# A change to a kernel

A Trainium2 kernel in raw Bass. Each change is traced through the code before it is run; then its result is given, and at the end why.

## The inputs

From the reference program:

~~~python
D_MODEL = 1024
BATCH = 1
SEQ = 512
DEPTH = 1
SC_WIDTH = 512
SC_GROUPS = 4
SC_KERNEL = 3
DN_HEADS = 8
DN_DK = 64
DN_DV = 64
DN_KEY = DN_HEADS * DN_DK
DN_VAL = DN_HEADS * DN_DV
DN_CONV = 4
DN_CHUNK = 64
PEER_HEADS = 8
PEER_NKEYS = 128
PEER_EXPERTS = PEER_NKEYS * PEER_NKEYS
PEER_QDIM = 256
PEER_HALF = PEER_QDIM // 2
PEER_TOPK = 16
PEER_BLOCK = 128
NORM_EPS = 1e-6
IN_SIZES = (SC_WIDTH, SC_WIDTH, SC_WIDTH, DN_KEY, DN_KEY, DN_VAL, DN_VAL,
            DN_HEADS, DN_HEADS, D_MODEL, D_MODEL)
IN_COLS = 3 * SC_WIDTH + 2 * DN_KEY + 2 * DN_VAL + 2 * DN_HEADS + 2 * D_MODEL
kernel_name = "hybrid_conv_deltanet_peer_block"
_drawn_inputs = setup_inputs
def setup_inputs(seed: int = 0) -> dict:
    key = jax.random.key(seed)
    ks = jax.random.split(key, 24)
    D = D_MODEL
    nrm = jax.random.normal
    f32 = jnp.float32
    dt = jnp.exp(jax.random.uniform(ks[9], (DEPTH, DN_HEADS), f32,
                                    np.log(1e-3).astype(np.float32), np.log(1e-1).astype(np.float32)))
    return {
        "x": nrm(ks[0], (BATCH, SEQ, D), f32),
        "c": nrm(ks[1], (BATCH, D), f32),
        "w_ada": nrm(ks[2], (DEPTH, D, 6 * D), f32) * (0.5 * D ** -0.5),
        "b_ada": nrm(ks[3], (DEPTH, 6 * D), f32) * 0.01,
        "norm_pre_mix": 1.0 + 0.05 * nrm(ks[4], (DEPTH, D), f32),
        "norm_post_mix": 1.0 + 0.05 * nrm(ks[5], (DEPTH, D), f32),
        "w_in_mix": nrm(ks[6], (DEPTH, D, IN_COLS), f32) * D ** -0.5,
        "sc_conv_w": nrm(ks[7], (DEPTH, SC_KERNEL, SC_WIDTH), f32) * SC_KERNEL ** -0.5,
        "dn_conv_w": nrm(ks[8], (DEPTH, DN_CONV, 2 * DN_KEY + DN_VAL), f32) * DN_CONV ** -0.5,
        "dn_a_log": jnp.log(jax.random.uniform(ks[10], (DEPTH, DN_HEADS), f32, 1.0, 16.0)),
        "dn_dt_bias": dt + jnp.log(-jnp.expm1(-dt)),
        "dn_out_norm": 1.0 + 0.05 * nrm(ks[11], (DEPTH, DN_DV), f32),
        "w_sc_out": nrm(ks[12], (DEPTH, SC_WIDTH, D), f32) * SC_WIDTH ** -0.5,
        "w_dn_out": nrm(ks[13], (DEPTH, DN_VAL, D), f32) * DN_VAL ** -0.5,
        "w_mix_out": nrm(ks[14], (DEPTH, D, D), f32) * D ** -0.5,
        "norm_pre_ffn": 1.0 + 0.05 * nrm(ks[15], (DEPTH, D), f32),
        "norm_post_ffn": 1.0 + 0.05 * nrm(ks[16], (DEPTH, D), f32),
        "peer_w_q": nrm(ks[17], (DEPTH, D, PEER_HEADS * PEER_QDIM), f32) * D ** -0.5,
        "peer_sub_keys": nrm(ks[18], (DEPTH, PEER_HEADS, 2, PEER_NKEYS, PEER_HALF), f32) * PEER_HALF ** -0.5,
        "peer_u": nrm(ks[19], (PEER_EXPERTS, D), f32) * D ** -0.5,
        "peer_v": nrm(ks[20], (PEER_EXPERTS, D), f32) * (PEER_HEADS * PEER_TOPK) ** -0.5,
    }
def setup_inputs(seed=0):
    import zlib
    import numpy as np
    out = dict(_drawn_inputs(seed))
    spreads = {}
    factors = {'norm_post_ffn': 4.041}
    for name, (base, spread) in spreads.items():
        noise = np.random.default_rng([zlib.crc32(name.encode()), seed]).standard_normal(out[name].shape)
        drawn = base * np.exp(spread * noise) if base else spread * noise
        out[name] = __import__('jax').numpy.asarray(drawn.astype(out[name].dtype))
    for name, factor in factors.items():
        out[name] = (out[name] * factor).astype(out[name].dtype)
    return out
~~~

## The kernel

This version passes the check below. Parts that the changes do not touch are left out, as marked.

~~~python
from contextlib import ExitStack
import numpy as np
import concourse.bass as bass
from concourse import mybir
F32 = mybir.dt.float32
F32R = mybir.dt.float32r
U32 = mybir.dt.uint32
ALU = mybir.AluOpType
ACT = mybir.ActivationFunctionType
AX = mybir.AxisListType
P = 128
T = 512
D = 1024
TT = T // P
KT = D // P
H, DK = 8, 64
HJ = H // 2
CH = 64
# ... lines 19 to 21 left out
N_SC, N_QKV, N_Z = 12, 12, 4
N_PROJ = N_SC + N_QKV + N_Z
NEG = -1e30
PH, TOPK, NKEYS = 8, 16, 128
AB = 32 + H
WRING = 4
# ... lines 28 to 33 left out
G = 4
# ... lines 35 to 53 left out
class Steps:
    def __init__(self, sem, names, base=0):
        self.sem, self.base, self.at = sem, base, {n: i + 1 for i, n in enumerate(names)}
        assert len(self.at) == len(names)
        self.names, self.n = names, 0
    def after(self, name, it=0, back=0):
        value = self.base + self.at[name] - back * len(self.names)
        assert value > 0 or (back and not isinstance(it, int)), (name, value)
        return self.sem, it * len(self.names) + value
    def step(self, name):
        assert self.names[self.n % len(self.names)] == name, (name, self.names[self.n % len(self.names)])
        self.n += 1
        return self.sem, 1
def constants():
# ... lines 68 to 82 left out
    wide = np.concatenate([v.astype(np.float32) for v in parts.values()], axis=1)
# ... lines 84 to 89 left out
    small = np.concatenate([a.reshape(H, -1).astype(np.float32) for a in (sel_head, sel_pair, carry)], 1)
    return widths, np.ascontiguousarray(wide), np.ascontiguousarray(small)
def program(nc, a, out, spill, acts):
    widths = constants()[0]
    starts = {n: sum(list(widths.values())[:i]) for i, n in enumerate(widths)}
    with ExitStack() as top:
        def sb(ctx, name, shape, dt=F32):
            return ctx.enter_context(nc.sbuf_tensor(name, shape, dt))
        def sem(ctx, name):
            return ctx.enter_context(nc.semaphore(name))
        bank = [top.enter_context(nc.psum_tensor(f"bank{i}", [P, 512], F32)) for i in range(6)]
        bank_pair = top.enter_context(nc.psum_tensor("bank_pair", [P, D], F32))
        bank += [bank_pair[:, 512 * n:512 * n + 512] for n in range(2)]
        cst = sb(top, "cst", [P, sum(widths.values())])
        C = {n: cst[:, at:at + widths[n]] for n, at in starts.items()}
        eps = sb(top, "eps", [P, 1])
        mod = sb(top, "mod", [P, MOD])
        norms = sb(top, "norms", [P, 4, KT])
        x_tok = sb(top, "x_tok", [P, TT, D])
        stat = sb(top, "stat", [P, 4, TT])
        row_ffn = sb(top, "row_ffn", [P, D])
        h_hi = sb(top, "h_hi", [P, KT, T], F32R)
        h_lo = sb(top, "h_lo", [P, KT, T], F32R)
# ... lines 113 to 122 stand in the diff
                env["sel_head"] = small[:, 0:4 * P].rearrange("h (n m) -> h n m", n=H)
                env["sel_pair"] = small[:, 4 * P:8 * P].rearrange("h (n m) -> h n m", n=HJ)
                env["carry"] = small[:, 8 * P:8 * P + T]
                env["decay_rows"] = sb(delta, "decay_rows", [H, 3, T])
                env["decay_cols"] = sb(delta, "decay_cols", [P, 3, TT, H])
                env["e_kd"] = sb(delta, "e_kd", [P, TT, H])
                env["e_g"] = sb(delta, "e_g", [P, TT, H])
                env["be_g"] = sb(delta, "be_g", [P, TT, H])
                env["neg_sel"] = sb(delta, "neg_sel", [H, H])
                env["dt_bias"] = sb(delta, "dt_bias", [H, 1])
# ... lines 133 to 144 stand in the diff
        with ExitStack() as late:
            env["own_act"] = sb(late, "own_act", [P, NS])
            env["own_rows"] = own_rows = sb(late, "own_rows", [P, R, D])
            env["row_landed"] = row_landed = [sem(late, f"row_landed{i}") for i in range(R)]
            env["row_used"] = row_used = sem(late, "row_used")
            tables = (a["u_rows"].rearrange("a b d -> (a b) d"), a["peer_v"].rearrange("a b d -> (a b) d"))
            def fetch(pool, n):
                if n >= R:
                    pool.wait_ge(row_used, n - R + 1)
# ... lines 154 to 160 stand in the diff
            with ExitStack() as pick:
                env["idxT"] = sb(pick, "idxT", [P, 2, TD])
# ... lines 163 to 166 left out
def project_stage(nc, a, env):
    g = env
    bank, C, mod, norms, stat, eps = g["bank"], g["C"], g["mod"], g["norms"], g["stat"], g["eps"]
    x_tok, h_hi, h_lo, qkvT, zT = (g[n] for n in ("x_tok", "h_hi", "h_lo", "qkvT", "zT"))
    rows, cols, e_kd, e_g, be_g, neg_sel = (g[n] for n in ("decay_rows", "decay_cols", "e_kd", "e_g", "be_g", "neg_sel"))
    sel_head, carry = g["sel_head"], g["carry"]
    wring, w_hi, w_lo = g["wring"], g["w_hi"], g["w_lo"]
# ... lines 174 to 180 stand in the diff
    N_HERE = N_QKV + N_Z
    with ExitStack() as ctx:
        ada = sb(ctx, "ada", [P, AR, D])
# ... lines 184 to 210 stand in the diff
        xT_ps, proj_ps, ss_ps, ab_ps = bank[0:NB], bank[0:4], bank[4], bank[5]
        spread_ps = (bank[5], bank[4])
        with nc.Block() as block:
            @block.sync
            def _(sp):
                def ada_load(n):
                    if n >= AR:
                        sp.wait_ge(ada_used, n - AR + 1)
                    sp.dma_start(ada[:, n % AR], a["w_ada"][ADA[n]]).then_inc(s_ada[n % AR], 16)
                sp.dma_start(c_in[:], a["c_row"]).then_inc(s_c, 16)
# ... lines 221 to 227 stand in the diff
                    sp.dma_start(wring[:, n], a["w_proj"][n]).then_inc(s_w[n], 16)
                n_ada = NA1
                for n in range(WRING, N_HERE + WRING):
# ... lines 231 to 233 left out
                    sp.wait_ge(lo_ready, n - WRING + 1)
                    sp.dma_start(wring[:, n % WRING], a["w_proj"][n]).then_inc(s_w[n % WRING], 16)
            @block.tensor
            def _(pe):
                def turn(k):
                    for t in range(TT):
                        last = nc.tensor.transpose(xT_ps[k % NB][:, t * P:(t + 1) * P], xn[:, t * D + k * P:t * D + (k + 1) * P], C["ident"])
                    last.then_inc(*E.step(f"xT{k}"))
                pe.wait_ge(s_const, 16)
                pe.wait_ge(*V.after(f"xn{TT - 1}"))
                for k in range(NB):
# ... lines 245 to 251 stand in the diff
                    if k + NB < KT:
                        turn(k + NB)
                last.then_inc(ab_done, 1)
                for n in range(N_HERE):
                    pe.wait_ge(lo_ready, n + 1)
# ... lines 257 to 273 left out
                    for m in {11: (0, 1), 12: (2, 3), 13: (4, 5), 14: (6, 7)}.get(n, ()):
# ... lines 275 to 279 left out
                        nc.tensor.matmul(spread_ps[m % 2][:], sel16[:, m * P:(m + 1) * P], nrm[:], start=True, stop=True).then_inc(spread_done, 1)
            @block.gpsimd
# ... lines 282 to 307 stand in the diff
                nc.scalar.activation(stat[:, 1, :], stat[:, 0, :], ACT.Sqrt, bias=eps[:], scale=1.0 / D).then_inc(*A.step("std"))
                def split(n):
                    act.wait_ge(s_w[n % WRING], 16 * (n // WRING) + 16)
                    nc.scalar.activation(w_hi[:, n % 2], wring[:, n % WRING], ACT.Copy).then_inc(hi_ready, 1)
                for k in range(KT):
                    if k % K2 == 0:
# ... lines 314 to 327 stand in the diff
                    nc.scalar.activation(qkvT[:, n, :], acc[:, n % 2, :], ACT.Silu).then_inc(silu_done, 1)
                    if n < 8:
# ... lines 330 to 332 left out
                        nc.scalar.activation(sq[:, n % 2, :], qkvT[:, n, :], ACT.Square).then_inc(sq_done, 1)
# ... lines 334 to 340 left out
                for n in range(N_HERE):
                    act.wait_ge(tile_done, n + 1)
                    split(n + 2)
                    if n >= N_QKV:
# ... lines 345 to 351 stand in the diff
                        act.wait_ge(*V.after("cols"))
                        nc.scalar.activation(e_kd[:], cols[:, 2], ACT.Exp).then_inc(exped, 1)
                        nc.scalar.activation(e_g[:], cols[:, 0], ACT.Exp).then_inc(exped, 1)
            @block.vector
            def _(dve):
                nc.vector.memset(eps[:], EPS).then_inc(*V.step("eps"))
                def mod_column(n):
                    m = ADA[n]
                    dve.wait_ge(s_ada[n % AR], 16 * (n // AR + 1))
                    nc.vector.scalar_tensor_tensor(ada[:, n % AR], ada[:, n % AR], 1.0, c_row[:], ALU.mult, ALU.mult,
                                                   accum_out=mod[:, m:m + 1]).then_inc(ada_used, 1)
                dve.wait_ge(*A.after("c_silu"))
# ... lines 364 to 375 stand in the diff
                    nc.vector.tensor_tensor(mod[:, sh], mod[:, sh], b_ada[:, sh], ALU.add).then_inc(*V.step(f"shift{k}"))
                    nc.vector.tensor_tensor(mod[:, sc], mod[:, sc], b_ada[:, sc], ALU.add).then_inc(*V.step(f"scale_b{k}"))
                    dve.wait_ge(*V.after(f"scale_b{k}"))
# ... lines 379 to 387 stand in the diff
                nc.vector.tensor_scalar(ga[:, 0, :], ab_ps[0:H, :], g["dt_bias"][:], None, ALU.add).then_inc(*V.step("a_bias"))
# ... lines 389 to 407 left out
                for n in range(N_QKV):
# ... lines 409 to 417 left out
                    if n == 1:
# ... lines 419 to 422 left out
                        nc.vector.tensor_tensor_scan(rows[:, 0, :], carry, ga[:, 1, :], 0.0, ALU.mult, ALU.add).then_inc(*V.step("G"))
                        dve.wait_ge(*V.after("G"))
# ... lines 425 to 431 stand in the diff
                        dve.wait_ge(cols_turned, 1)
# ... lines 433 to 442 left out
def delta_stage(nc, a, env):
    g_ = env
    bank, C, eps = g_["bank"], g_["C"], g_["eps"]
    qkvT, zT = g_["qkvT"], g_["zT"]
    rows, cols, e_kd, e_g, be_g, neg_sel = (g_[n] for n in ("decay_rows", "decay_cols", "e_kd", "e_g", "be_g", "neg_sel"))
    sel_head, sel_pair, carry = g_["sel_head"], g_["sel_pair"], g_["carry"]
    sb, sem = g_["sb"], g_["sem"]
    scT, sc_w, h_hi, h_lo = (g_[n] for n in ("scT", "sc_w", "h_hi", "h_lo"))
    wring, w_hi, w_lo = g_["wring"], g_["w_hi"], g_["w_lo"]
    s_w, hi_ready, lo_ready, tile_done = (g_[n] for n in ("w_landed", "w_hi_ready", "w_lo_ready", "tile_done"))
# ... lines 453 to 455 left out
    N0 = N_QKV + N_Z
    G2 = range(2)
    with ExitStack() as ctx:
# ... lines 459 to 504 left out
        V0 = Steps(sv, pre_v)
        V, A, E = Steps(sv, loop_v, len(pre_v)), Steps(sa, loop_a), Steps(se, loop_e)
        Q0, Q = Steps(spl, ["row"]), Steps(spl, loop_p, 1)
        def flat(t):
            return t.rearrange("p j m -> p (j m)")
        def mask(name):
            return C[name].unsqueeze(1).to_broadcast([P, HJ, CH])
# ... lines 512 to 515 left out
        RC = tuple(slice(CH * c, CH * c + CH) for c in range(2))
# ... lines 517 to 533 stand in the diff
                        act.wait_ge(sc_mul, tt)
                    nc.scalar.activation(sc_c, sc_ps, ACT.Copy).then_inc(sc_taken, 1)
                    split(3 * tt + 2)
                    act.wait_ge(*E.after("GT", tt))
                    nc.scalar.activation(flat(egT[:]), bank[3][:], ACT.Exp).then_inc(*A.step("egT"))
# ... lines 539 to 564 left out
                    split(3 * tt + 4)
            @block.gpsimd
            def _(pool):
                def by_head(at):
                    nc.gpsimd.tensor_copy(g_row[:], rows[:, 0, at])
                    return nc.gpsimd.tensor_tensor(g_heads[:], rows[:, 0, at].unsqueeze(1).to_broadcast([H, H, P]),
# ... lines 571 to 579 stand in the diff
                    nc.gpsimd.tensor_copy(qkv[:], qkvT[:, :, slice(tt * P, tt * P + P)]).then_inc(*Q.step("tile"))
                    if tt:
                        rest(3 * tt + 1)
                    for g in G2:
                        pool.wait_ge(*V.after(f"L{g}", tt))
                        nc.gpsimd.tensor_tensor(W["A", g][:], L[:], mask("neg_near"), ALU.mult).then_inc(*Q.step(f"near{g}"))
                        pool.wait_ge(*V.after(f"LT{g}", tt))
                        nc.gpsimd.tensor_tensor(W["AT", g][:], LT[:], mask("neg_nearT"), ALU.mult).then_inc(*Q.step(f"nearT{g}"))
                        nc.gpsimd.tensor_tensor(W["CT", g][:], LT[:], mask("neg_farT"), ALU.mult).then_inc(*Q.step(f"farT{g}"))
# ... lines 589 to 594 stand in the diff
                    n = N0 + m
                    if part.start == 0:
                        pe.wait_ge(lo_ready, n + 1)
# ... lines 598 to 609 left out
                for tt in range(TT):
# ... lines 611 to 619 left out
                    def by_chunk(name, n, products):
                        for j in range(HJ):
                            for r in RC:
                                lhs, rhs = products(j, r)
                                dst = bank[n][r, j * CH:(j + 1) * CH]
# ... lines 625 to 629 left out
                            nc.tensor.matmul(c4(g)[r], C["ones"][0:H, 0:CH], g_heads[:, g * HJ:g * HJ + HJ, r], start=True, stop=False)
# ... lines 631 to 714 left out
            def _(dve):
                nc.vector.memset(S[:], 0.0).then_inc(*V0.step("S0"))
                for tt in range(TT):
# ... lines 718 to 814 left out
                    nc.vector.scalar_tensor_tensor(zT[:, :, tok], b4(2), g_["out_norm"][:], zT[:, :, tok], ALU.mult, ALU.mult).then_inc(*V.step("oT"))
def merge_stage(nc, a, env):
    g_ = env
    bank, C, mod, norms, stat, eps = g_["bank"], g_["C"], g_["mod"], g_["norms"], g_["stat"], g_["eps"]
# ... lines 819 to 830 stand in the diff
        sg, part = (work[:, 2 * n:2 * n + 2, :].rearrange("p b (n t) -> p b n t", n=2) for n in range(2))
        xn = tmp = work
        m_hi = sb(ctx, "merged_hi", [P, KT, T], F32R)
        m_lo = sb(ctx, "merged_lo", [P, KT, T], F32R)
# ... lines 835 to 843 stand in the diff
        post_v = [x for t in range(TT + 1) for x in ([f"ss{t}", f"rstd{t}", f"y0_{t}", f"y1_{t}", f"x{t}"] if t < TT else [])
                  + ([f"rstd2_{t - 1}"] if t else [])]
        post_a = [x for t in range(TT + 1) for x in ([f"sq0_{t}", f"sq1_{t}", f"std{t}"] if t < TT else [])
                  + ([f"sqx{t - 1}", f"std2_{t - 1}"] if t else [])]
        sv, sa, se = (sem(ctx, f"mg_{n}") for n in ("vector", "scalar", "tensor"))
        V0, A0, E0 = Steps(sv, pre_v), Steps(sa, [f"row{n}" for n in range(4)]), Steps(se, [f"row{n}" for n in range(4)])
        V = Steps(sv, loop_v, len(pre_v) + len(loop_v))
        V2, A2 = Steps(sv, post_v, len(pre_v) + (1 + n_loop) * len(loop_v)), Steps(sa, post_a, 4)
        E2 = Steps(se, [f"y{half}_{t}" for t in range(TT) for half in range(2)], 4)
        PARTS = ((0, 0), (0, 1), (1, 0))
# ... lines 854 to 873 stand in the diff
                    for k in range(kn):
# ... lines 875 to 888 stand in the diff
                                pe.wait_ge(*V0.after("br_lo1"))
# ... lines 890 to 895 stand in the diff
                                                w[r][:, slot, 4 * half:4 * half + 4, :].rearrange("p k m -> p (k m)"),
# ... lines 897 to 944 stand in the diff
                        for half in range(2):
                            act.wait_ge(*E2.after(f"y{half}_{t}"))
                            nc.scalar.activation(tmp[:, t, half * 512:half * 512 + 512], bank[2 * t + half][:], ACT.Square,
                                                 accum_out=ss[:, t, half:half + 1]).then_inc(*A2.step(f"sq{half}_{t}"))
                        act.wait_ge(*V2.after(f"ss{t}"))
                        nc.scalar.activation(stat[:, 1, t:t + 1], stat[:, 0, t:t + 1], ACT.Sqrt, bias=eps[:], scale=1.0 / D).then_inc(*A2.step(f"std{t}"))
# ... lines 951 to 957 left out
            def _(dve):
# ... lines 959 to 965 left out
                for n, x in enumerate((scT, oT)):
                    dve.wait_ge(br_ready, n + 1)
                    nc.vector.tensor_tensor(br_lo[:, n], x[:], br_hi[:, n].bitcast(F32), ALU.subtract).then_inc(*V0.step(f"br_lo{n}"))
                dve.wait_ge(*V0.after("br_lo1"))
                dve.sem_inc(sv, len(loop_v))
                with dve.Fori(0, n_loop) as i:
                    for b in range(2):
# ... lines 973 to 979 stand in the diff
                        dve.wait_ge(*V.after(f"sum{b}", i))
                        hi = m_hi[:, bass.ds(i * 2 + b, 1), :].rearrange("p k t -> p (k t)")
                        nc.vector.tensor_copy(hi, m).then_inc(*V.step(f"hi{b}"))
                        dve.wait_ge(*V.after(f"hi{b}", i))
                        nc.vector.tensor_tensor(m_lo[:, bass.ds(i * 2 + b, 1), :].rearrange("p k t -> p (k t)"), m, hi.bitcast(F32),
                                                ALU.subtract).then_inc(*V.step(f"lo{b}"))
# ... lines 986 to 1000 left out
def retrieve_stage(nc, a, env, acts):
    g_ = env
    bank, C, mod, norms, stat, x_tok, h_hi, h_lo = (g_[n] for n in ("bank", "C", "mod", "norms", "stat", "x_tok", "h_hi", "h_lo"))
    idxT, gateT = g_["idxT"], g_["gateT"]
    h_own, own_row, own_gate, own_act, rows = g_["h_own"], g_["own_row"], g_["own_gate"], g_["own_act"], g_["own_rows"]
    row_landed, row_used, fetch = g_["row_landed"], g_["row_used"], g_["fetch"]
    sb, sem = g_["sb"], g_["sem"]
# ... lines 1008 to 1011 left out
    K2 = TOPK * TOPK
    KC = TOPK + 7 * 8 + 8
    NQ = 2 * PH
    WR, HR = G, 3
# ... lines 1016 to 1018 left out
    with ExitStack() as ctx:
        xn = rows
        h_raw = sb(ctx, "h_raw", [P, 2, T])
        scale2 = sb(ctx, "scale2", [P, KT])
        w = g_["v_tile"][:].rearrange("p n (k m) -> p n k m", k=KT)
        w_hi = sb(ctx, "piece_hi", [P, HR, KT, P], F32R)
        w_lo = sb(ctx, "piece_lo", [P, HR, KT, P], F32R)
# ... lines 1026 to 1033 left out
        ts = sb(ctx, "top", [P, TT, TOPK])
# ... lines 1035 to 1040 left out
        s_w = [sem(ctx, f"piece_landed{i}") for i in range(WR)]
# ... lines 1042 to 1045 left out
            sem(ctx, f"rt_{n}") for n in ("hi_ready", "lo_ready", "piece_done", "gelu_done", "x_turned", "h_turned", "h_ready", "q_ready", "own_scored",
                                          "own_copied", "scored", "copied", "own_exp", "exped", "turned", "own_listed"))
# ... lines 1048 to 1057 left out
        V0 = Steps(sv, pre_v)
# ... lines 1059 to 1064 left out
        with nc.Block() as block:
            @block.sync
            def _(sp):
# ... lines 1068 to 1075 left out
            def _(pe):
# ... lines 1077 to 1148 left out
            def _(act):
                def split(n):
                    act.wait_ge(s_w[n % WR], 16 * (n // WR) + 16)
                    nc.scalar.activation(w_hi[:, n % HR], w[:, n % WR], ACT.Copy).then_inc(hi_ready, 1)
# ... lines 1153 to 1178 left out
                for k in range(KT):
# ... lines 1180 to 1182 left out
                    nc.scalar.activation(h_raw[:, k % 2], bank[k][:], ACT.Identity, bias=mod[:, SH2 + k:SH2 + k + 1],
                                         scale=scale2[:, k:k + 1]).then_inc(h_ready, 1)
# ... lines 1185 to 1211 left out
            def _(pool):
                def rest(n):
                    pool.wait_ge(hi_ready, n + 1)
                    nc.gpsimd.tensor_tensor(w_lo[:, n % HR], w[:, n % WR], w_hi[:, n % HR].bitcast(F32), ALU.subtract).then_inc(lo_ready, 1)
# ... lines 1216 to 1283 left out
                    nc.vector.tensor_scalar(a_, pos[:, S], 3, None, ALU.logical_shift_right).then_inc(*V.step("shift"))
# ... lines 1285 to 1309 left out
                nc.vector.tensor_scalar(scale2[:], mod[:, SC2:SC2 + KT], 1.0, None, ALU.add).then_inc(*V0.step("scale_p"))
# ... lines 1311 to 1362 left out
def scatter_stage(nc, a, env, spill, acts):
    g_ = env
    bank, C, idxT, gateT, h_hi, h_lo = (g_[n] for n in ("bank", "C", "idxT", "gateT", "h_hi", "h_lo"))
    h_own, own_act, rows = g_["h_own"], g_["own_act"], g_["own_rows"]
    row_landed, row_used, fetch = g_["row_landed"], g_["row_used"], g_["fetch"]
    vt, ut, s_v, s_u = g_["v_tile"], g_["u_tile"], g_["v_landed"], g_["u_landed"]
    sb, sem = g_["sb"], g_["sem"]
    UT = 8
    UB, SLOTS = TB // UT, 2
    NU = UB * SLOTS
    RH = 4
    WR = 3
    NQ = 4
    with ExitStack() as ctx:
# ... lines 1377 to 1380 left out
        w_hi = sb(ctx, "u_early_hi", [P, 2, KT, P], F32R)
        w_lo = sb(ctx, "u_early_lo", [P, 2, KT, P], F32R)
        gel = sb(ctx, "gelu_early2", [P, 2, TD])
        s_w = [sem(ctx, f"u_early_landed{i}") for i in range(WR)]
        s_gel = [sem(ctx, f"gelu2_stored{i}") for i in range(2)]
        hi_ready, lo_ready, piece_done, gelu_done = (sem(ctx, f"sc_{n}") for n in ("hi_ready", "lo_ready", "piece_done", "gelu_done"))
# ... lines 1387 to 1389 left out
        V, E, A = Steps(sv, units), Steps(se, units, NU), Steps(sa, units, NU)
# ... lines 1391 to 1444 left out
                def split(i, m):
                    act.wait_ge(s_w[m % WR], i * (16 * U_ITER // WR) + (16 * (m // WR) + 16))
                    nc.scalar.activation(w_hi[:, m % 2], w[:, m % WR], ACT.Copy).then_inc(hi_ready, 1)
# ... lines 1448 to 1509 left out
    g_ = env
    bank, eps, x_tok, h_hi, h_lo, row_ffn = (g_[n] for n in ("bank", "eps", "x_tok", "h_hi", "h_lo", "row_ffn"))
    h_own, own_gate, own_act, rows = g_["h_own"], g_["own_gate"], g_["own_act"], g_["own_rows"]
    row_landed, row_used, fetch = g_["row_landed"], g_["row_used"], g_["fetch"]
    vt, ut, s_v, s_u = g_["v_tile"], g_["u_tile"], g_["v_landed"], g_["u_landed"]
    sb, sem = g_["sb"], g_["sem"]
# ... lines 1516 to 1650 left out
                def rest(dst, src, hi):
                    return nc.vector.tensor_tensor(dst, src, hi.bitcast(F32), ALU.subtract)
# ... lines 1653 to 1728 left out
    _, wide, narrow = constants()
# ... lines 1730 to 1735 left out
        "w_proj": np.concatenate([cols(w_in, qkv, 12), cols(w_in, z, 4), sc_tiles], 0),
# ... lines 1737 to 1767 left out
~~~

## The check

Each version is built for the chip and then run in the instruction-level simulator with its race detector on. The run must end, and the outputs must be finite and agree with the reference within bounds. A version can fail by a data race, a semaphore race, a deadlock, NaN or inf, wrong values, a read of memory that it has not written, or a refusal by the build. The simulator fills memory that was never written with NaN and refuses most reads of bytes that still belong to an earlier tile. The race detector takes semaphore waits and drains, with what follows from them, as order. Queue order serves between TensorE's matmuls and transposes, except in the row-tile case below; on another engine it does not order a compute instruction's write after an earlier compute instruction's read, whatever the distance. It also counts as data races, when nothing orders them, two engines on one PSUM bank and 32-partition quadrant, reads included; two matmuls from different row tiles of one tiling mode into one bank and quadrant; and two Pool instructions in which different Q7 cores both read or both write the same 16 partitions, the cores being counted from each operand's start partition. A wait on an engine's compute instruction covers its earlier compute instructions. Most reads of SBUF or PSUM bytes last written under another tensor's name are refused, padding included.

## Change 1, to the kernel above

~~~diff
--- before.py
+++ after.py
@@ -113,10 +113,17 @@
         h_own = sb(top, "h_own", [P, D])
         own_row = sb(top, "own_row", [P, PH * TOPK], U32)
         own_gate = sb(top, "own_gate", [P, PH * TOPK])
+        ring = sb(top, "weight_ring", [P, WRING, D])
         env = dict(locals())
         with ExitStack() as mix:
             env["zT"] = sb(mix, "zT", [P, HJ, T])
             env["scT"] = sb(mix, "scT", [P, HJ, T])
+            env["wring"] = ring[:].rearrange("p n (k m) -> p n k m", k=KT)
+            env["w_hi"] = sb(mix, "wring_hi", [P, 2, KT, P], F32R)
+            env["w_lo"] = sb(mix, "wring_lo", [P, 2, KT, P], F32R)
+            env["w_landed"] = [sem(mix, f"w_landed{i}") for i in range(WRING)]
+            for name in ("w_hi_ready", "w_lo_ready", "tile_done"):
+                env[name] = sem(mix, name)
             with ExitStack() as delta:
                 env["qkvT"] = sb(delta, "qkvT", [P, 12, T])
                 env["small"] = small = sb(delta, "small", [H, 8 * P + T])
@@ -133,12 +140,6 @@
                 env["a_log"] = sb(delta, "a_log", [H, 1])
                 env["out_norm"] = sb(delta, "out_norm", [P, 1])
                 env["sc_w"] = sb(delta, "sc_w", [P, HJ, 3])
-                env["wring"] = sb(delta, "wring", [P, WRING, KT, P])
-                env["w_hi"] = sb(delta, "wring_hi", [P, 2, KT, P], F32R)
-                env["w_lo"] = sb(delta, "wring_lo", [P, 2, KT, P], F32R)
-                env["w_landed"] = [sem(delta, f"w_landed{i}") for i in range(WRING)]
-                for name in ("w_hi_ready", "w_lo_ready", "tile_done"):
-                    env[name] = sem(delta, name)
                 project_stage(nc, a, env)
                 delta_stage(nc, a, env)
             merge_stage(nc, a, env)
@@ -154,7 +155,7 @@
                 pool.indirect_dma_start(own_rows[:, n % R], None, tables[n // NS],
                                         bass.IndirectOffsetOnAxis(ap=own_row[:, n % NS:n % NS + 1], axis=0)).then_inc(row_landed[n % R], 16)
             env["fetch"] = fetch
-            env["v_tile"] = sb(late, "v_tile", [P, G, D])
+            env["v_tile"] = ring
             env["u_tile"] = sb(late, "u_tile", [P, 2, KT, P])
             env["v_landed"] = [sem(late, f"v_landed{i}") for i in range(G)]
             env["u_landed"] = [sem(late, f"u_landed{i}") for i in range(2)]
@@ -174,7 +175,7 @@
     s_w, hi_ready, lo_ready, tile_done = (g[n] for n in ("w_landed", "w_hi_ready", "w_lo_ready", "tile_done"))
     c_row = g["bank_pair"]
     sb, sem = g["sb"], g["sem"]
-    AR, K2 = 6, 2
+    AR, K2 = 8, 2
     NB = 5
     ADA = [m for k in range(0, KT, K2) for m in (*range(SH1 + k, SH1 + k + K2), *range(SC1 + k, SC1 + k + K2))] + list(range(GT1, MOD))
     NA1 = 2 * KT
@@ -184,27 +185,29 @@
         w_ab = sb(ctx, "w_ab", [P, KT * AB])
         wab = sb(ctx, "wab_parts", [P, 2, KT * AB], F32R)
         wab_hi, wab_lo = wab[:, 0], wab[:, 1]
-        h_raw = sb(ctx, "h_raw1", [P, 2, T])
+        h_raw = g["scT"][:, 2:4, :]
         xn = sb(ctx, "xn", [P, TT * D])
         acc = xn[:, 0:2 * T].rearrange("p (n t) -> p n t", n=2)
         ga = xn[0:H, 2 * T:5 * T].rearrange("p (n t) -> p n t", n=3)
-        sq = sb(ctx, "square", [P, 2, T])
+        sq = g["scT"][:, 0:2, :]
         nrm = sb(ctx, "norm", [2 * H, T])
-        sel16 = sb(ctx, "sel16", [2 * H, KT * P])
+        sel16 = g["row_ffn"][0:2 * H, :]
         c_in = g["h_own"]
         b_ada = sb(ctx, "b_ada", [P, MOD])
         scale1 = sb(ctx, "scale1", [P, KT])
         dn_w = sb(ctx, "dn_w", [P, 12, 4])
         exp_a = sb(ctx, "exp_a", [H, 1])
-        s_c, s_const, s_x, s_small, s_wab = (sem(ctx, n) for n in ("c_landed", "const_landed", "x_landed", "small_landed", "wab_landed"))
+        s_c, s_const, s_small, s_wab = (sem(ctx, n) for n in ("c_landed", "const_landed", "small_landed", "wab_landed"))
+        s_x = [sem(ctx, f"x_landed{t}") for t in range(TT)]
+        h_low = sem(ctx, "h_low_ready")
         s_ada = [sem(ctx, f"ada_landed{i}") for i in range(AR)]
         (ada_used, ab_hi, ab_lo, ab_done, conv_done, silu_done, z_done, sq_done, ss_done, norm_done,
          inv_done, spread_done, unit_done, conv_chain, cols_turned, exped, last_v) = (sem(ctx, n) for n in (
              "ada_used", "ab_hi_ready", "ab_lo_ready", "ab_done", "conv_done",
              "silu_done", "z_done", "square_done", "square_sum_done", "norm_done", "norm_inverted", "norm_spread", "unit_done", "conv_chain",
              "cols_turned", "gates_exped", "p_last"))
-        V = Steps(sem(ctx, "p_vector"), ["eps", "rstd"] + [f"xn{t}" for t in range(TT)]
-                  + [x for k in range(0, KT, K2) for x in (f"shift{k}", f"scale_b{k}", f"scale_p{k}", f"scale{k}", *(f"lo{k + j}" for j in range(K2)))]
+        V = Steps(sem(ctx, "p_vector"), ["eps"] + [f"{x}0" for x in ("shift", "scale_b", "scale_p", "scale")] + ["rstd"] + [f"xn{t}" for t in range(TT)]
+                  + [f"{x}{k}" for k in range(K2, KT, K2) for x in ("shift", "scale_b", "scale_p", "scale")]
                   + ["a_bias", "a_max", "a_neg", "a_min", "b_plus", "beta", "softplus", "g", "G", "G_left", "cols", "be_g"])
         A = Steps(sem(ctx, "p_scalar"), ["c_silu"] + [f"sq{t}" for t in range(TT)] + ["std"] + [x for k in range(KT) for x in (f"h{k}", f"hi{k}")])
         E = Steps(sem(ctx, "p_tensor"), [f"xT{k}" for k in range(KT)])
@@ -221,7 +224,7 @@
                 for n in range(2 * K2):
                     ada_load(n)
                 for t in range(TT):
-                    sp.dma_start(x_tok[:, t, :], a["x"][t * P:(t + 1) * P, :]).then_inc(s_x, 16)
+                    sp.dma_start(x_tok[:, t, :], a["x"][t * P:(t + 1) * P, :]).then_inc(s_x[t], 16)
                 for n in range(2 * K2, NA1):
                     ada_load(n)
                 for n in range(WRING):
@@ -245,7 +248,7 @@
                     turn(k)
                 pe.wait_ge(ab_lo, 1)
                 for k in range(KT):
-                    pe.wait_ge(*V.after(f"lo{k}"))
+                    pe.wait_ge(h_low, k + 1)
                     c = slice(k * AB, (k + 1) * AB)
                     for n, (ww, x) in enumerate(((wab_hi, h_hi), (wab_hi, h_lo), (wab_lo, h_hi))):
                         last = nc.tensor.matmul(ab_ps[0:AB, :], ww[:, c], x[:, k, :], start=(k == 0 and n == 0), stop=(k == KT - 1 and n == 2))
@@ -282,26 +285,35 @@
             def _(pool):
                 pool.wait_ge(ab_hi, 1)
                 nc.gpsimd.tensor_tensor(wab_lo, w_ab[:], wab_hi.bitcast(F32), ALU.subtract).then_inc(ab_lo, 1)
-                for n in range(N_HERE + 2):
+                def rest(n):
                     pool.wait_ge(hi_ready, n + 1)
                     nc.gpsimd.tensor_tensor(w_lo[:, n % 2], wring[:, n % WRING], w_hi[:, n % 2].bitcast(F32), ALU.subtract).then_inc(lo_ready, 1)
+                for k in range(KT):
+                    pool.wait_ge(*A.after(f"hi{k}"))
+                    nc.gpsimd.tensor_tensor(h_lo[:, k, :], h_raw[:, k % 2], h_hi[:, k, :].bitcast(F32), ALU.subtract).then_inc(h_low, 1)
+                    if k == KT - 3:
+                        rest(0)
+                for n in range(1, N_HERE + 2):
+                    rest(n)
             @block.scalar
             def _(act):
                 act.dma_start(w_ab[:], a["w_ab"]).then_inc(s_wab, 16)
+                act.dma_start(g["cst"][:], a["wide"]).then_inc(s_const, 16)
                 small = ((b_ada[:], "b_ada"), (norms[:], "norms"), (g["small"][:], "narrow"), (g["sc_w"][:], "sc_w"),
                          (dn_w[:], "dn_w"), (g["dt_bias"][:], "dt_bias"), (g["a_log"][:], "a_log"),
-                         (g["out_norm"][:], "out_norm"), (sel16[:], "sel16"))
-                for dst, name in small:
+                         (g["out_norm"][:], "out_norm"), (sel16, "sel16"))
+                for dst, name in small[:3]:
                     act.dma_start(dst, a[name]).then_inc(s_small, 16)
-                act.dma_start(g["cst"][:], a["wide"]).then_inc(s_const, 16)
                 act.wait_ge(s_c, 16)
                 for n in range(2):
                     last = nc.scalar.activation(c_row[:, 512 * n:512 * n + 512], c_in[:, 512 * n:512 * n + 512], ACT.Silu)
                 last.then_inc(*A.step("c_silu"))
+                for dst, name in small[3:]:
+                    act.dma_start(dst, a[name]).then_inc(s_small, 16)
                 act.wait_ge(s_wab, 16)
                 nc.scalar.activation(wab_hi, w_ab[:], ACT.Copy).then_inc(ab_hi, 1)
-                act.wait_ge(s_x, 16 * TT)
                 for t in range(TT):
+                    act.wait_ge(s_x[t], 16)
                     nc.scalar.activation(xn[:, t * D:(t + 1) * D], x_tok[:, t, :], ACT.Square, accum_out=stat[:, 0, t:t + 1]).then_inc(*A.step(f"sq{t}"))
                 act.wait_ge(*A.after(f"sq{TT - 1}"))
                 act.wait_ge(*V.after("eps"))
@@ -314,14 +326,14 @@
                         act.wait_ge(*V.after(f"scale{k}"))
                     act.wait_ge(*E.after(f"xT{k}"))
                     if k >= 2:
-                        act.wait_ge(*V.after(f"lo{k - 2}"))
+                        act.wait_ge(h_low, k - 1)
                     nc.scalar.activation(h_raw[:, k % 2], xT_ps[k % NB][:], ACT.Identity, bias=mod[:, SH1 + k:SH1 + k + 1],
                                          scale=scale1[:, k:k + 1]).then_inc(*A.step(f"h{k}"))
                     act.wait_ge(*A.after(f"h{k}"))
                     nc.scalar.activation(h_hi[:, k, :], h_raw[:, k % 2], ACT.Copy).then_inc(*A.step(f"hi{k}"))
                     if k == KT - 3:
                         split(0)
-                    if k == KT - 2:
+                    if k == KT - 1:
                         split(1)
                 def silu(n):
                     act.wait_ge(conv_done, n + 1)
@@ -345,7 +357,7 @@
                         nc.scalar.activation(zT[:, n - N_QKV, :], proj_ps[n % 4][:], ACT.Silu).then_inc(z_done, 1)
                     if 1 <= n <= N_QKV:
                         silu(n - 1)
-                    if n == 10:
+                    if n == 9:
                         act.wait_ge(ss_done, 8)
                         nc.scalar.activation(nrm[:], ss_ps[0:2 * H, :], ACT.Sqrt, bias=eps[0:2 * H]).then_inc(norm_done, 1)
                     if n == N_QKV:
@@ -364,12 +376,13 @@
                 for k in range(0, KT, K2):
                     for n in range(2 * k, 2 * k + 2 * K2):
                         mod_column(n)
+                        if n == 5:
+                            dve.wait_ge(*A.after("std"))
+                            nc.vector.reciprocal(stat[:, 2, :], stat[:, 1, :]).then_inc(*V.step("rstd"))
+                            dve.wait_ge(*V.after("rstd"))
+                            for t in range(TT):
+                                nc.vector.tensor_scalar(xn[:, t * D:(t + 1) * D], x_tok[:, t, :], stat[:, 2, t:t + 1], None, ALU.mult).then_inc(*V.step(f"xn{t}"))
                     if k == 0:
-                        dve.wait_ge(*A.after("std"))
-                        nc.vector.reciprocal(stat[:, 2, :], stat[:, 1, :]).then_inc(*V.step("rstd"))
-                        dve.wait_ge(*V.after("rstd"))
-                        for t in range(TT):
-                            nc.vector.tensor_scalar(xn[:, t * D:(t + 1) * D], x_tok[:, t, :], stat[:, 2, t:t + 1], None, ALU.mult).then_inc(*V.step(f"xn{t}"))
                         dve.wait_ge(s_small, 16 * 9)
                     dve.wait_ge(ada_used, 2 * k + 2 * K2)
                     sh, sc = slice(SH1 + k, SH1 + k + K2), slice(SC1 + k, SC1 + k + K2)
@@ -379,9 +392,6 @@
                     nc.vector.tensor_scalar(scale1[:, k:k + K2], mod[:, sc], 1.0, None, ALU.add).then_inc(*V.step(f"scale_p{k}"))
                     dve.wait_ge(*V.after(f"scale_p{k}"))
                     nc.vector.tensor_tensor(scale1[:, k:k + K2], scale1[:, k:k + K2], norms[:, 0, k:k + K2], ALU.mult).then_inc(*V.step(f"scale{k}"))
-                    for j in range(k, k + K2):
-                        dve.wait_ge(*A.after(f"hi{j}"))
-                        nc.vector.tensor_tensor(h_lo[:, j, :], h_raw[:, j % 2], h_hi[:, j, :].bitcast(F32), ALU.subtract).then_inc(*V.step(f"lo{j}"))
                 nc.vector.tensor_scalar(neg_sel[:], sel_head[:, :, 0:1].rearrange("h n o -> h (n o)"), -1.0, None, ALU.mult)
                 dve.wait_ge(*E.after(f"xT{KT - 1}"))
                 dve.wait_ge(ab_done, 1)
@@ -425,7 +435,7 @@
                         by_chunk = rows[:, 0, :].rearrange("h (n c) -> h n c", c=CH)
                         nc.vector.tensor_tensor(rows[:, 2, :].rearrange("h (n c) -> h n c", c=CH), by_chunk[:, :, CH - 1:CH].to_broadcast([H, T // CH, CH]),
                                                 by_chunk, ALU.subtract).then_inc(*V.step("G_left"))
-                    if n == 10:
+                    if n == 9:
                         dve.wait_ge(norm_done, 1)
                         nc.vector.reciprocal(nrm[:], nrm[:]).then_inc(inv_done, 1)
                     if n == 8:
@@ -517,17 +527,16 @@
         with nc.Block() as block:
             @block.sync
             def _(sp):
-                for n in range(N0 + WRING, N_PROJ):
+                for n in range(N0 + WRING, N_PROJ + WRING):
                     sp.wait_ge(lo_ready, n - WRING + 1)
-                    sp.dma_start(wring[:, n % WRING], a["w_proj"][n]).then_inc(s_w[n % WRING], 16)
+                    sp.dma_start(wring[:, n % WRING], a["w_proj"][n] if n < N_PROJ else a["w_merge"][n - N_PROJ]).then_inc(s_w[n % WRING], 16)
             @block.scalar
             def _(act):
                 def split(m):
                     n = N0 + m
-                    if n < N_PROJ:
-                        act.wait_ge(tile_done, n - 1)
-                        act.wait_ge(s_w[n % WRING], 16 * (n // WRING) + 16)
-                        nc.scalar.activation(w_hi[:, n % 2], wring[:, n % WRING], ACT.Copy).then_inc(hi_ready, 1)
+                    act.wait_ge(tile_done, n - 1)
+                    act.wait_ge(s_w[n % WRING], 16 * (n // WRING) + 16)
+                    nc.scalar.activation(w_hi[:, n % 2], wring[:, n % WRING], ACT.Copy).then_inc(hi_ready, 1)
                 for tt in range(TT):
                     act.wait_ge(tile_done, N0 + 3 * tt + 1)
                     if tt:
@@ -571,9 +580,8 @@
                                                    neg_sel[:].unsqueeze(2).to_broadcast([H, H, P]), ALU.mult)
                 def rest(m):
                     n = N0 + m
-                    if n < N_PROJ:
-                        pool.wait_ge(hi_ready, n + 1)
-                        nc.gpsimd.tensor_tensor(w_lo[:, n % 2], wring[:, n % WRING], w_hi[:, n % 2].bitcast(F32), ALU.subtract).then_inc(lo_ready, 1)
+                    pool.wait_ge(hi_ready, n + 1)
+                    nc.gpsimd.tensor_tensor(w_lo[:, n % 2], wring[:, n % WRING], w_hi[:, n % 2].bitcast(F32), ALU.subtract).then_inc(lo_ready, 1)
                 by_head(slice(0, P)).then_inc(*Q0.step("row"))
                 for tt in range(TT):
                     pool.wait_ge(*V.after("oT", tt, 1))
@@ -589,6 +597,7 @@
                     by_head(slice((tt * P + P) % T, (tt * P + P) % T + P)).then_inc(*Q.step("row"))
                     rest(3 * tt + 2)
                     rest(3 * tt + 3)
+                rest(3 * TT + 1)
             @block.tensor
             def _(pe):
                 def sc_product(m, part=slice(0, KT)):
@@ -819,12 +828,12 @@
     x_tok, h_hi, h_lo, scT, oT = g_["x_tok"], g_["h_hi"], g_["h_lo"], g_["scT"], g_["zT"]
     row_ffn = g_["row_ffn"]
     sb, sem = g_["sb"], g_["sem"]
+    wring, w_hi, w_lo = g_["wring"], g_["w_hi"], g_["w_lo"]
+    s_w, hi_ready, lo_ready, piece_done = (g_[n] for n in ("w_landed", "w_hi_ready", "w_lo_ready", "tile_done"))
     NM, NW = 3 * KT, 4 * KT
+    B = N_PROJ
     with ExitStack() as ctx:
         row_mix = sb(ctx, "row_mix", [P, D])
-        wm = sb(ctx, "merge_w", [P, 2, KT, P])
-        w_hi = sb(ctx, "merge_w_hi", [P, 2, KT, P], F32R)
-        w_lo = sb(ctx, "merge_w_lo", [P, 2, KT, P], F32R)
         br_hi = sb(ctx, "branches_hi", [P, 2, HJ, T], F32R)
         br_lo = sb(ctx, "branches_lo", [P, 2, HJ, T], F32R)
         work = sb(ctx, "merge_work", [P, TT, D])
@@ -835,9 +844,7 @@
         diag = sb(ctx, "diag", [P, KT, P])
         gate = sb(ctx, "gate", [P, 2, KT])
         ss = sb(ctx, "y_squares", [P, TT, 2])
-        s_m = [sem(ctx, f"merge_landed{i}") for i in range(2)]
-        hi_ready, lo_ready, piece_done, sg_ready, br_ready = (sem(ctx, n) for n in (
-            "mg_hi_ready", "mg_lo_ready", "mg_piece_done", "mg_sigmoid_ready", "mg_branch_hi"))
+        sg_ready, br_ready = (sem(ctx, n) for n in ("mg_sigmoid_ready", "mg_branch_hi"))
         pre_v = ["gate0", "diag0", "gate1", "diag1", "br_lo0", "br_lo1"]
         loop_v = [f"{x}{b}" for b in range(2) for x in ("sc", "dn", "sum", "hi", "lo")]
         n_loop = KT // 2
@@ -854,20 +861,19 @@
         with nc.Block() as block:
             @block.sync
             def _(sp):
-                for b in range(2):
-                    sp.dma_start(wm[:, b], a["w_merge"][b]).then_inc(s_m[b], 16)
-                with sp.Fori(1, NW // 2) as i:
-                    for b in range(2):
-                        sp.wait_ge(lo_ready, i * 2 + (b - 1))
-                        sp.dma_start(wm[:, b], a["w_merge"][i * 2 + b]).then_inc(s_m[b], 16)
+                with sp.Fori(1, NW // WRING) as i:
+                    for b in range(WRING):
+                        sp.wait_ge(lo_ready, i * WRING + (B + b - WRING + 1))
+                        sp.dma_start(wring[:, b], a["w_merge"][i * WRING + b]).then_inc(s_w[b], 16)
             @block.tensor
             def _(pe):
-                for n in range(2):
-                    pe.wait_ge(*V0.after(f"diag{n}"))
-                    for half in range(2):
-                        for k in range(HJ):
-                            last = nc.tensor.matmul(bank[4 + 2 * n + half][:, k * P:(k + 1) * P], C["ones"], diag[:, HJ * half + k, :], start=True, stop=True)
-                        last.then_inc(*E0.step(f"row{2 * n + half}"))
+                def rows():
+                    for n in range(2):
+                        pe.wait_ge(*V0.after(f"diag{n}"))
+                        for half in range(2):
+                            for k in range(HJ):
+                                last = nc.tensor.matmul(bank[4 + 2 * n + half][:, k * P:(k + 1) * P], C["ones"], diag[:, HJ * half + k, :], start=True, stop=True)
+                            last.then_inc(*E0.step(f"row{2 * n + half}"))
                 w = (w_hi, w_lo)
                 def products(out, slot, k0, x):
                     kn = x[0].shape[1]
@@ -875,14 +881,14 @@
                         for n, (l, r) in enumerate(PARTS):
                             last = nc.tensor.matmul(out, w[l][:, slot, k0 + k, :], x[r][:, k, :], start=(k == 0 and n == 0), stop=(k == kn - 1 and n == 2))
                     return last
-                with pe.Fori(0, n_loop) as i:
+                for i in range(n_loop):
                     for b in range(2):
                         pe.wait_ge(*V.after(f"dn{b}", i, 1))
                         if b == 1:
                             pe.wait_ge(*A0.after("row3"))
                         for n in range(3):
                             m = 3 * b + n
-                            pe.wait_ge(lo_ready, i * 6 + (m + 1))
+                            pe.wait_ge(lo_ready, B + i * 6 + m + 1)
                             if n < 2:
                                 last = products(bank[4 * b + n][:], m % 2, 0, (h_hi[:], h_lo[:]))
                             else:
@@ -890,6 +896,8 @@
                                 for q in range(2):
                                     last = products(bank[4 * b + 2 + q][:], m % 2, HJ * q, (br_hi[:, q], br_lo[:, q]))
                             last.then_inc(piece_done, 1)
+                            if i == 0 and m == 1:
+                                rows()
                 def mix(k, slot, t, half, start, stop):
                     for n, (l, r) in enumerate(PARTS):
                         last = nc.tensor.matmul(bank[2 * t + half][:], (m_hi, m_lo)[l][:, k, t * P:(t + 1) * P],
@@ -897,48 +905,52 @@
                                                 start=(start and n == 0), stop=(stop and n == 2))
                     return last
                 outs = [(t, half) for t in range(TT) for half in range(2)]
-                for k in range(KT - 2):
-                    pe.wait_ge(lo_ready, NM + k + 1)
+                for k in range(KT):
+                    pe.wait_ge(lo_ready, B + NM + k + 1)
                     for t, half in outs:
                         if k == 0 and (t, half) in ((0, 0), (TT // 2, 0)):
                             pe.wait_ge(*V.after(f"lo{t // (TT // 2)}", n_loop - 1))
-                        last = mix(k, k % 2, t, half, k == 0, False)
-                    last.then_inc(piece_done, 1)
-                pe.wait_ge(lo_ready, NW)
-                for t, half in outs:
-                    mix(KT - 2, 0, t, half, False, False)
-                    mix(KT - 1, 1, t, half, False, True).then_inc(*E2.step(f"y{half}_{t}"))
+                        last = mix(k, k % 2, t, half, k == 0, k == KT - 1)
+                        if k == KT - 1:
+                            last.then_inc(*E2.step(f"y{half}_{t}"))
+                    if k < KT - 1:
+                        last.then_inc(piece_done, 1)
             @block.gpsimd
             def _(pool):
-                with pool.Fori(0, NW // 2) as i:
-                    for b in range(2):
-                        pool.wait_ge(hi_ready, i * 2 + (b + 1))
-                        nc.gpsimd.tensor_tensor(w_lo[:, b], wm[:, b], w_hi[:, b].bitcast(F32), ALU.subtract).then_inc(lo_ready, 1)
+                def rest(b, ready):
+                    pool.wait_ge(hi_ready, ready)
+                    nc.gpsimd.tensor_tensor(w_lo[:, b % 2], wring[:, b], w_hi[:, b % 2].bitcast(F32), ALU.subtract).then_inc(lo_ready, 1)
+                for b in range(2, WRING):
+                    rest(b, B + b + 1)
+                with pool.Fori(1, NW // WRING) as i:
+                    for b in range(WRING):
+                        rest(b, i * WRING + (B + b + 1))
             @block.scalar
             def _(act):
-                def split(b, landed):
-                    act.wait_ge(s_m[b], landed)
-                    nc.scalar.activation(w_hi[:, b], wm[:, b], ACT.Copy).then_inc(hi_ready, 1)
-                for b in range(2):
-                    split(b, 16)
+                def split(m):
+                    n = B + m
+                    act.wait_ge(s_w[n % WRING], 16 * (n // WRING) + 16)
+                    nc.scalar.activation(w_hi[:, n % 2], wring[:, n % WRING], ACT.Copy).then_inc(hi_ready, 1)
                 for n, x in enumerate((scT, oT)):
                     nc.scalar.activation(br_hi[:, n], x[:], ACT.Copy).then_inc(br_ready, 1)
-                for n in range(4):
-                    act.wait_ge(*E0.after(f"row{n}"))
-                    dst = (row_mix, row_ffn)[n // 2]
-                    nc.scalar.activation(dst[:, 512 * (n % 2):512 * (n % 2) + 512], bank[4 + n][:], ACT.Copy).then_inc(*A0.step(f"row{n}"))
-                with act.Fori(0, n_loop) as i:
+                def rows():
+                    for n in range(4):
+                        act.wait_ge(*E0.after(f"row{n}"))
+                        dst = (row_mix, row_ffn)[n // 2]
+                        nc.scalar.activation(dst[:, 512 * (n % 2):512 * (n % 2) + 512], bank[4 + n][:], ACT.Copy).then_inc(*A0.step(f"row{n}"))
+                for i in range(n_loop):
                     for m in range(6):
                         b, n = m // 3, m % 3
-                        act.wait_ge(piece_done, i * 6 + (m + 1))
-                        split(m % 2, i * 48 + 16 * (m // 2 + 2))
+                        act.wait_ge(piece_done, B + i * 6 + m + 1)
+                        split(i * 6 + m + 2)
                         if n < 2:
                             act.wait_ge(*V.after(f"dn{b}", i, 1))
                             nc.scalar.activation(sg[:, b, n, :], bank[4 * b + n][:], ACT.Sigmoid).then_inc(sg_ready, 1)
-                with act.Fori(0, KT // 2 - 1) as i:
-                    for b in range(2):
-                        act.wait_ge(piece_done, i * 2 + (NM + b + 1))
-                        split(b, i * 16 + 8 * NM + 32)
+                        if i == 0 and m == 1:
+                            rows()
+                for k in range(KT - 2):
+                    act.wait_ge(piece_done, B + NM + k + 1)
+                    split(NM + k + 2)
                 act.wait_ge(*V.after("sum1", n_loop - 1))
                 for t in range(TT + 1):
                     if t < TT:
@@ -973,7 +985,7 @@
                         m = part[:, b, 0, :]
                         for n, x in enumerate(("sc", "dn")):
                             dve.wait_ge(sg_ready, i * 4 + (2 * b + n + 1))
-                            dve.wait_ge(piece_done, i * 6 + (3 * b + 3))
+                            dve.wait_ge(piece_done, i * 6 + (B + 3 * b + 3))
                             nc.vector.tensor_tensor(part[:, b, n, :], sg[:, b, n, :], bank[4 * b + 2 + n][:], ALU.mult).then_inc(*V.step(f"{x}{b}"))
                         dve.wait_ge(*V.after(f"dn{b}", i))
                         nc.vector.tensor_tensor(m, m, part[:, b, 1, :], ALU.add).then_inc(*V.step(f"sum{b}"))
~~~

### Trace

1. The diff, in order.
   - Top: `weight_ring` [P,4,1024] moves to `top`; `wring` becomes a view of it, and `w_hi`, `w_lo` and their semaphores move to `mix`.
   - `v_tile` becomes `ring`.
   - Project: `AR` 6 to 8; `h_raw` and `sq` become halves of `scT`; `sel16` becomes `row_ffn[0:16]`; `s_x` is split per tile; `h_low` is new; the `V` list is reordered.
   - PE waits `h_low`; Pool now makes `h_lo`; ACT reorders its DMAs; `split(1)` moves to k=7; the norm moves from n=10 to n=9.
   - DVE: `rstd` and `xn` move to n==5, and the `lo` subtractions go.
   - Delta: loads run on into `w_merge` pieces 0 to 3, splits and rests into pieces 0 and 1.
   - Merge: a four-slot ring, counts offset by `B`=28, `rows()` moved, and the last two pieces of the mix done separately.

2. Does the `V` list match issue order? For k=0 the columns are n=0..3, so `n == 5` is not met, and `shift0, scale_b0, scale_p0, scale0` follow `eps`. For k=2, n=4..7 meets 5: `rstd`, `xn0..3`, then `shift2`... The list reads exactly so. `xn` waits `std`, which ACT issues after all four `s_x[t]` and after waiting `sq3`. That covers both the `x_tok` landing and ACT's own earlier writes to `xn`.

3. Do the small loads still precede their readers? DVE waits `s_small` at 144 before `shift0`. ACT issues three before Silu and six after; DVE's own `c_silu` wait precedes, so all nine are issued. PE's read of `sel16` follows `h_low`, whose chain goes back through `hi0` and `scale0` to that wait.

4. Does the `h_lo` chain on Pool hold? ACT k=2 waits `h_low` 1, so `h_raw[0]` has been read by Pool. Pool waits `A.after("hi{k}")`. PE at k waits `h_low` k+1, then `turn(k+5)` overwrites bank k%5; `hi{k}` comes after `h{k}` read that bank. At k=5 Pool calls `rest(0)` after incrementing `h_low` to 6, and ACT issues `split(0)` right after `hi5`. ACT k=7 needs `h_low` 6, already given. `split(0)` needs `s_w[0]`, which SP issues after `ada_load(15)`, needing `ada_used` 8. DVE no longer waits on `hi`, and its n=5 waits need `x_tok`, loaded before `ada` 4. No cycle.

5. Are the borrowed buffers clean? `sq` is `scT[:, 0:2]` and `h_raw` is `scT[:, 2:4]`, disjoint. Both are read only in the project block; the writes of `scT` come in delta. `sel16` needs 8·128=1024 columns, the width of `row_ffn`; merge rewrites all of `row_ffn` by ACT. Each is written and read under its own tensor's name.

6. Can the norm at n=9 hang? ACT issues `split(11)` first, then `silu(8)`, then waits `ss_done` 8. The eighth square is from `silu(7)`, issued by ACT at trip 8. PE's placement of the sums is in omitted lines, but the spreads at PE n=11 depend on the norm, so the sums come no later. PE tile 10 needs `lo_ready` 11 (split at trip 8), tile 11 needs `split(11)`, already issued. Bank reuse needs conv 6 or 7, before DVE trip 9, where DVE waits `norm_done`. The early wait closes.

7. Delta counts. SP loads n=20..31; n=31 waits `lo_ready` 28, the rest of n=27 in the same slot 3. The printed splits 3tt+2 and 3tt+4, with one omitted between, reach m=13 (n=29), which waits `tile_done` 28: PE's twelve tiles on top of 16. Earlier trips have the same form of wait on their own third tile. Rests: 2,3 in trip 0; 4,5,6; 7,8,9; 10,11,12; then 13. Pool thus ends `lo_ready` at 30. `rest(13)` waits `hi_ready` 30, which `split(13)` supplies, and PE needs no rest past n=27 here.

8. Merge counts. SP at i=1,b=0 waits 4+25=29, the rest of n=28 in slot 0; at i=7,b=3 it waits 56, the rest of n=55. Slot sums: 8 loads each before merge, so n=32 waits 16·8+16=144, right; the last is n=59, 240. Pool first rests b=2,3 at `hi_ready` 31,32, then i=1,b=0 at 33. ACT splits pieces 2..25 in the loop and 26..31 after, each after the piece two earlier: `split(m+2)` follows `piece_done` B+m+1. `w_lo` inherits that order through `hi_ready`. PE's last wait is 28+24+8=60=`lo_ready`'s final value.

9. Does the moved `rows()` break anything? PE at i=0 waits `V.after("dn0",0,1)`=16+2-10=8, positive, so the assertion passes; it is met after DVE's `sem_inc`, hence after the diag steps. DVE's wait for `br_ready` is met because ACT issues `br_hi` first. PE runs pieces 0 and 1 in banks 0 and 1, then rows in banks 4..7. ACT copies rows after `split(3)` and the second sigmoid; piece 2 needs `split(2)`, already issued. Bank 4 is rewritten only after `A0.after("row3")`. No cycle, no shared bank.

10. The mix tail: k=6 and k=7 take slots 0 and 1 with separate waits; `start` only at k=0, `stop` at k=7. `E2` steps fire at k=7 in order t, half, matching its list. Each output has its own bank, so no group clears another's bits; the Trainium skill's PSUM page makes `first_mm` act on the whole 2 KiB bank and quadrants written. DVE's `piece_done` threshold gained B.

11. Space. Project: +8 KiB for `ada`, −12 for `h_raw`, `sq` and `sel16`. Merge grows 8 KiB to about 193 KiB plus `cst`; the former project total was about 199 KiB plus `cst` and was built, so merge lies below it. Late trades `v_tile` for `ring`, same shape. Semaphores grow by a handful against the 256 on the core that the Trainium skill's overview states, of which some are reserved.

12. Operands. Pool's new subtraction takes SBUF only, all 128 partitions from 0, so each Q7 core keeps to its own 16 partitions. `v_tile` reuse in retrieve follows merge's block end and stays under one name.

13. Forecast: no fault found. The riskiest access is the ring and semaphores carried across delta and merge; `lo_ready` at `i * WRING + (B + b - WRING + 1)` and the matching `s_w` totals close it. What remains uncertain is the omitted `ss` placement and the third split.

Verdict before the run: it passes the check (chance of passing: 86 in 100).

### Result

The version deadlocked.

~~~text
DeadlockException: Deadlock detected!
simulate(): machine quiescent with 11 timeline(s) still parked — deadlock:
  Core 0: PE waits for DVE, DVE waits for PE.
  The program has branches, so an instruction said to be still to come may never run.
  Core 0: PE is stuck at I-4282 (EventSemaphore, just before kernel.py:882): mg_vector (Sem154) is 2 and must be >= 8. DVE I-5333 (TensorTensor, kernel.py:974) would add 1, but DVE is stuck at it; 38 more instructions would add to it.
  Core 0: DVE is stuck at I-5333 (TensorTensor, kernel.py:974): mg_tensor (Sem156) is 0 and must be >= 2. PE I-4336 (Matmult, kernel.py:875) would add 1, but comes 52 instructions after I-4282, where PE is stuck; 11 more instructions would add to it.
  Core 0: PL is stuck at I-5124 (TensorTensor, kernel.py:922): w_hi_ready (Sem104) is 30 and must be >= 31. ACT I-5158 (Activation, kernel.py:933) would add 1, but comes 1 instruction after I-5157, where ACT is stuck; 29 more instructions would add to it.
  Core 0: SP is stuck at I-15193 (FusedRegOps
~~~

## Trying a fix

PE waits for `mg_vector` >= 8 at 2. That is `V.after("dn0", 0, 1)` = 16 + 2 - 10, met only by `dve.sem_inc(sv, len(loop_v))`, after `br_lo1`. DVE has done `gate0` and `diag0`; its next product, likely `diag1` in the left-out lines, needs `mg_tensor` >= 2, the step `row1`. Moving PE's `rows()` behind piece 1 put `row1` after the wait, closing the circle; ACT and Pool queue behind it. The SP line is cut. Pieces 0 and 1 use banks 0 and 1, which have no earlier reader in this block, so the first wait guards nothing; piece 2 waits for `br_lo1` itself. Dropping that wait keeps `rows()` moved. ACT's equal wait needs no change: neither `row1` nor `split(2)` depends on it.

~~~diff
--- before.py
+++ after.py
@@ -884,5 +884,6 @@
                 for i in range(n_loop):
                     for b in range(2):
-                        pe.wait_ge(*V.after(f"dn{b}", i, 1))
+                        if i or b:
+                            pe.wait_ge(*V.after(f"dn{b}", i, 1))
                         if b == 1:
                             pe.wait_ge(*A0.after("row3"))
~~~

PE now runs pieces 0 and 1 with `lo_ready` 29 and 30 already given, then rows 0 and 1; DVE can write `diag1` and go on to its `sem_inc`, which frees ACT's first sigmoid. Piece 2 needs `split(2)`, issued before that sigmoid. Banks 4 to 7 stay guarded by `row3`, and no count or space changes. The remaining risk is a second fault in the ring's later trips or in the retrieval's reuse of `weight_ring`. Chance of passing: 87 in 100.

The patched version passed the check.

The run confirms that removing PE's first wait for `dn0` ends the circle, and that ACT's equal wait may stay; the patched version was not run on a chip. The patch cures the fault and gives up nothing of the change. The guess that DVE's blocked product is `diag1` was wrong. `mg_vector` stands at 2 and `pre_v` fixes the order `gate0`, `diag0`, `gate1`, `diag1`, so the blocked instruction, which would add the third count, is `gate1`. The wait for `row1` stands ahead of `gate1` and so holds back `diag1` and the `sem_inc` as well; the circle is the same. Calling `rows()` ahead of the loop again would also break the circle, but would take back that move.

## Why change 1 failed

The deciding rule is that a wait on an engine may ask only for what its supplier can deliver without later work of that same engine. It comes from the code and the message.

In the passing kernel the row products stood ahead of the loop, so the first-trip wait was always reached with both rows made. At i=0 no earlier `dn` exists to protect.

A chip would hang too (not run): the Trainium skill's page on hangs lists unsatisfiable semaphore waits.

The trace in hindsight. Step 9 reached the place and computed the threshold, then wrote "it is met after DVE's `sem_inc`, hence after the diag steps" and closed with "No cycle". The quoted clause holds, but "No cycle" is false. The step assumed the diag steps could finish without PE, and never asked what `diag1` needs, although PE's move of `rows()` was the change under review.

The printed lines point to it. `diag` is one [P, KT, P] buffer, and `rows()` reads `diag[:, HJ * half + k, :]` for both n. DVE therefore cannot safely write `diag1` until the first pair of row products has read the buffer. DVE's own wait is in left-out lines, but the reuse of the buffer demands one before `diag1`, and the message shows it already at `gate1`.

Step 3 also reasons falsely that the `c_silu` wait means all nine small loads are issued: six are issued after `c_silu`. The wait `s_small` at `16 * 9` alone covers them. Step 13 placed the remaining doubt elsewhere.

To carry over. When a producer block moves behind an existing wait on its engine, work out what supplies that wait's first-trip value, and check that the supplier does not need the moved block, including through reuse of a single buffer such as `diag`.
